# A change to a kernel

A Trainium2 kernel in raw Bass. Each change is traced through the code before it is run; then its result is given, and at the end why.

## The inputs

From the reference program:

~~~python
D_MODEL = 1024
BATCH = 1
SEQ = 512
DEPTH = 2
DEC_BATCH = 8
DEC_SEQ = 4
PAST_LEN = 1024
PAGE_SIZE = 128
M_HEADS = 4
M_HEAD_DIM = D_MODEL // 8
M_WIDTH = M_HEADS * M_HEAD_DIM
CONV_WIDTH = 4
M_CHUNK = 64
A_HEAD_DIM = 64
A_HEADS = (D_MODEL // 2) // A_HEAD_DIM
A_KV_HEADS = A_HEADS // 2
A_GROUP = A_HEADS // A_KV_HEADS
A_WIDTH = A_HEADS * A_HEAD_DIM
A_KV_WIDTH = A_KV_HEADS * A_HEAD_DIM
IDX_HEADS = 8
IDX_DIM = 64
TOPK_MAX = 256
Q_BLOCK = 128
ROPE_THETA = 10000.0
D_FF = ((8 * D_MODEL // 3 + 255) // 256) * 256
NORM_EPS = 1e-6
PROJ_SPLITS = (M_WIDTH, M_WIDTH, M_WIDTH, M_WIDTH, M_HEADS, M_HEADS,
               A_WIDTH, A_KV_WIDTH, A_KV_WIDTH, IDX_HEADS * IDX_DIM, IDX_DIM, IDX_HEADS)
D_IN = sum(PROJ_SPLITS)
MIX_WIDTH = M_WIDTH + A_WIDTH
kernel_name = "hybrid_mlstm_dsa_decoder_step"
_drawn_inputs = setup_inputs
def setup_inputs(seed: int = 0) -> dict:
    key = jax.random.key(seed)
    ks = jax.random.split(key, 24)
    n_pages = PAST_LEN // PAGE_SIZE
    n_used = DEC_BATCH * n_pages
    n_pool = n_used + n_used // 4
    def nrm(k, shape, scale=1.0):
        return scale * jax.random.normal(k, shape, jnp.float32)
    page_table = jax.random.permutation(ks[5], n_pool)[:n_used].reshape(DEC_BATCH, n_pages).astype(jnp.int32)
    b_gate = jnp.concatenate([nrm(ks[13], (DEPTH, M_HEADS), 0.1),
                              3.0 + nrm(ks[14], (DEPTH, M_HEADS), 0.5)], axis=-1)
    return {
        "x_prompt": nrm(ks[0], (BATCH, SEQ, D_MODEL)),
        "x_sample": nrm(ks[1], (DEC_BATCH, DEC_SEQ, D_MODEL)),
        "cache_k": nrm(ks[2], (DEPTH, n_pool, PAGE_SIZE, A_KV_HEADS, A_HEAD_DIM)),
        "cache_v": nrm(ks[3], (DEPTH, n_pool, PAGE_SIZE, A_KV_HEADS, A_HEAD_DIM)),
        "cache_kidx": nrm(ks[4], (DEPTH, n_pool, PAGE_SIZE, IDX_DIM)),
        "page_table": page_table,
        "state_C": nrm(ks[6], (DEPTH, DEC_BATCH, M_HEADS, M_HEAD_DIM, M_HEAD_DIM), 0.1),
        "state_n": nrm(ks[7], (DEPTH, DEC_BATCH, M_HEADS, M_HEAD_DIM), 0.1),
        "state_m": nrm(ks[8], (DEPTH, DEC_BATCH, M_HEADS)),
        "state_conv": nrm(ks[9], (DEPTH, DEC_BATCH, CONV_WIDTH - 1, 2 * M_WIDTH)),
        "g_mix": 1.0 + nrm(ks[10], (DEPTH, D_MODEL), 0.1),
        "w_in": nrm(ks[11], (DEPTH, D_MODEL, D_IN), D_MODEL ** -0.5),
        "conv_w": nrm(ks[12], (DEPTH, CONV_WIDTH, 2 * M_WIDTH), CONV_WIDTH ** -0.5),
        "b_gate": b_gate,
        "g_mout": 1.0 + nrm(ks[15], (DEPTH, M_WIDTH), 0.1),
        "g_q": 1.0 + nrm(ks[16], (DEPTH, A_HEAD_DIM), 0.1),
        "g_k": 1.0 + nrm(ks[17], (DEPTH, A_HEAD_DIM), 0.1),
        "w_out": nrm(ks[18], (DEPTH, MIX_WIDTH, D_MODEL), MIX_WIDTH ** -0.5),
        "g_ffn": 1.0 + nrm(ks[19], (DEPTH, D_MODEL), 0.1),
        "w_gate_up": nrm(ks[20], (DEPTH, D_MODEL, 2 * D_FF), D_MODEL ** -0.5),
        "w_down": nrm(ks[21], (DEPTH, D_FF, D_MODEL), D_FF ** -0.5),
    }
def setup_inputs(seed=0):
    import zlib
    import numpy as np
    out = dict(_drawn_inputs(seed))
    spreads = {}
    factors = {'g_q': 2.869}
    for name, (base, spread) in spreads.items():
        noise = np.random.default_rng([zlib.crc32(name.encode()), seed]).standard_normal(out[name].shape)
        drawn = base * np.exp(spread * noise) if base else spread * noise
        out[name] = __import__('jax').numpy.asarray(drawn.astype(out[name].dtype))
    for name, factor in factors.items():
        out[name] = (out[name] * factor).astype(out[name].dtype)
    return out
~~~

## The kernel

This version passes the check below. Parts that the changes do not touch are left out, as marked.

~~~python
from contextlib import ExitStack
import concourse.bass as bass
from concourse import mybir
F32 = mybir.dt.float32
F32R = mybir.dt.float32r
I32 = mybir.dt.int32
ACT = mybir.ActivationFunctionType
ALU = mybir.AluOpType
AX = mybir.AxisListType
P = 128
D = 1024
KT = D // P
SEQ = 512
DB, DT = 8, 4
NS = DB * DT
T = SEQ + NS
HALF = T // 2
DEPTH = 2
PAGE = 128
PAGES = 8
PAST = PAGE * PAGES
CONV_ROW = 568
POOL = DB * PAGES * 5 // 4
MH = 4
KVH, QH, IH, HD = 4, 8, 8, 64
DFF = 2816
FT = DFF // P
EPS = 1e-6
NEG = -1e30
# ... lines 30 to 36 stand in the diff
MQ, MK, MV, MO, MI, AQ, AK, IQ, IK = 0, 512, 1024, 1536, 2048, 2056, 2568, 3080, 3592
SLABS = ([("small", 0, 80)]
         + [("tok", c, 512) for c in (IQ, AQ, AK, MV, MO)]
         + [("conv", MQ, 512), ("conv", MK, 512)]
         + [("out", 0, 512), ("out", 512, 512)] + [("ffn", 256 * j, 256) for j in range(FT // 2)]
         + [("down", P * j, P) for j in range(KT)])
CONV0 = 1 + 5 * 5
OUT0 = CONV0 + 8
FFN0 = OUT0 + 8
DOWN0 = FFN0 + 2 * FT
SLOTS = {"small": 1, "tok": 5, "conv": 4, "out": 4, "ffn": 4, "down": 1}
CHUNK0 = 1
FEAT0 = CHUNK0 + 5 * KT
def slots_before(i):
    return sum(SLOTS[kind] for kind, _, _ in SLABS[:i])
STORES = 2 + DB + 1 + 2
# ... lines 53 to 59 left out
def build(nc, A, O):
    ctx = ExitStack()
    with ctx:
        def sb(name, cols, rows=P, dt=F32):
            return ctx.enter_context(nc.sbuf_tensor(name, [rows, cols], dt))
        layer_semaphores = []
        def sem(name, layer=True):
            s = ctx.enter_context(nc.semaphore(name))
            if layer:
                layer_semaphores.append(s)
# ... lines 70 to 89 left out
        s_out_done = sem("out_done")
# ... lines 91 to 103 left out
        s_stored = sem("stored")
# ... lines 105 to 110 left out
        s_kt_turned = sem("kt_turned")
# ... lines 112 to 156 left out
        s_c_sum = sem("c_sum")
# ... lines 158 to 166 left out
        s_kt_copied = sem("kt_copied")
# ... lines 168 to 170 left out
        s_s_ptc = sem("s_ptc")
# ... lines 172 to 201 left out
        s_s_num = sem("s_num")
# ... lines 203 to 206 left out
        s_num = sem("num")
        s_s_turned = sem("s_turned")
# ... lines 209 to 212 left out
        s_a_turned = sem("a_turned")
        s_sample_mask = sem("sample_mask")
        s_s_logits = sem("s_logits")
# ... lines 216 to 218 left out
        s_dve_chain = sem("dve_chain")
# ... lines 220 to 239 left out
        pages = sb("pages", DB * PAGES, 1, I32)
        with ExitStack() as mixing:
            ring, proj, xn, cq, qk2, R4 = (mixing.enter_context(nc.sbuf_tensor(name, [P, cols], F32)) for name, cols in (
                ("ring", 2 * 4096),
                ("proj", 13860),
                ("xn", KT * T),
                ("cq", KT * T),
                ("qk2", KT * T),
                ("R4", 4224)))
        ring_low, h_high, x_high, x_low, w_split_even, w_split_odd = (ctx.enter_context(nc.sbuf_tensor(name, [P, cols], F32R)) for name, cols in (
            ("ring_low", 2 * 4096), ("h_high", 13860), ("x_high", KT * T), ("x_low", KT * T), ("w_split_even", KT * T), ("w_split_odd", 4096)))
        psum = ctx.enter_context(nc.psum_tensor("psum", [P, 8 * 512], F32))
        def ps(bank, n=1):
# ... lines 253 to 259 left out
        sqv = cq[:, :].rearrange("p (k t) -> p k t", k=KT)
# ... lines 261 to 263 left out
        def conv_row(m):
            buf, at = conv_place(m)
            return buf[:, at:at + CONV_ROW]
        def conv_samples(m):
            buf, at = conv_place(m)
            return buf[:, at + 3 + SEQ:at + 571].rearrange("p (b c) -> p b c", b=DB)[:, :, 0:DT]
        g80 = proj[:, 0:400].rearrange("p (t c) -> p t c", t=5)
        qi = proj[:, 400:3600].rearrange("p (t h d) -> p t h d", t=5, h=10)
        qk = proj[:, 3600:7440].rearrange("p (t h d) -> p t h d", t=5, h=12)
        va = proj[:, 7440:8720].rearrange("p (t c) -> p t c", t=5)
        mv = proj[:, 8720:11300].rearrange("p (t h c) -> p t h c", t=5, h=MH)
        mo = proj[:, 11300:13860].rearrange("p (t c) -> p t c", t=5)
        hid = proj[:, 0:FT * T].rearrange("p (f t) -> p f t", f=FT)
        htok = proj[:, 400:2960].rearrange("p (t h d) -> p t h d", t=5, h=MH)
        kw = xn[:, 0:2560].rearrange("p (t h d) -> p t h d", t=5, h=MH)
# ... lines 279 to 285 stand in the diff
        gr = ([rawr[0:MH, T * r:T * r + T] for r in range(3)]
              + [proj[0:MH, 8720 + T * r:8720 + T * r + T] for r in range(4)])
        rm, ra = pen[0:MH, 0:T], pen[0:MH, T:2 * T]
        relu_p = R4[:, 0:1024].rearrange("p (s c) -> p s c", s=2)
        relu_s = R4[:, 0:2 * KEYS].rearrange("p (g c) -> p g c", g=2)
        ki_pages = R4[:, 2400:3424].rearrange("p (s g d) -> p s g d", s=2, g=PAGES)
        wx = R4[0:NS, 3500:3756]
        sd = [buf.rearrange("p (s t) -> p s t", s=4) for buf in (R4[:, 0:2048], ring[:, 4096:6144])]
        dtmp = R4[:, 2048:3072].rearrange("p (s t) -> p s t", s=2)
        ct = R4[:, 3072:4096].rearrange("p (s t) -> p s t", s=2)
        kmask = R4[0:NS, 3072:4096]
        wP = small[:, 0:32].rearrange("p (t h) -> p t h", t=4)
        wS = small[:, 32:96].rearrange("p (g c) -> p g c", g=2)
        qiTs = small[0:HD, 96:352].rearrange("p (b c) -> p b c", b=DB)
# ... lines 300 to 320 left out
        s_pt = [buf.rearrange("p (g c) -> p g c", g=9) for buf in (proj[:, 11824:12976], rawr[:, 0:1152])]
        s_value = (ps(7)[:, 0:256], ps(0)[:, 0:256])
        s_logit = (psum[:, 0:KEYS], psum[:, 3 * 512 - NS:3 * 512 - NS + KEYS])
        small_ss = rawr[:, 1024:1084].rearrange("p (t h) -> p t h", t=5)
        m0T = tiny[0:MH, 0:8]
        bgate = tiny[0:MH, 8:10]
        mrow = tiny[0:MH, 46:55]
        winter = tiny[0:MH, 10:42]
        decT = tiny[0:8, 42:46]
        acol = gcols[:, 0:60].rearrange("p (t q h) -> p t q h", t=5, q=3)
        def logit_parts(g, turned):
            c = NS * g
            return ((s_logit[g][:, c:c + 512], turned[:, :, 0:512]), (s_logit[g][:, c + 512:c + PAST], turned[:, :, 512:PAST]),
                    (s_logit[g][:, PAST * (1 - g):PAST * (1 - g) + NS], kTnew))
        def halves_of(buf):
# ... lines 336 to 342 stand in the diff
        def v_pages(b):
            return V_PLACE[b].rearrange("p (g c) -> p g c", g=PAGES)
        k_in = (s_kpage_in0, s_kpage_in1, s_kpage_in2, s_kpage_in3, s_kpage_in4, s_kpage_in5, s_kpage_in6, s_kpage_in7)
        v_in = (s_vpage_in0, s_vpage_in1, s_vpage_in2, s_vpage_in3, s_vpage_in4, s_vpage_in5, s_vpage_in6, s_vpage_in7)
        def sig(f):
            return rawr[:, T * (f % 2):T * (f % 2) + T].rearrange("p (h t) -> p h t", h=2)
        def w_part(f, part):
            w = (w_split_even if f % 2 == 0 else w_split_odd)[:, 2048 * part:2048 * part + 2048]
            return w.rearrange("p (k u c) -> p k u c", k=KT, u=2)
        xh = x_high[:, :].rearrange("p (k t) -> p k t", k=KT)
        xl = x_low[:, :].rearrange("p (k t) -> p k t", k=KT)
        rstd_ffn = pen[:, 0:T]
        hh = h_high[:, 0:FT * T].rearrange("p (f t) -> p f t", f=FT)
        def hid_low(f):
            buf, c = (x_high, T * f) if f < 8 else (x_low, T * (f - 8)) if f < 16 else (w_split_odd, T * (f - 16))
            return buf[:, c:c + T]
        def down_part(c, part):
            at = 512 * (c % 8) + 256 * part
            return w_split_even[:, at:at + 256]
        CHUNKS = FT // 2
        def slab_view(i):
# ... lines 364 to 367 left out
            return ring[:, base:base + nk * cols].rearrange("p (k n) -> p k n", k=nk)
# ... lines 369 to 375 left out
        def chunk_high(s, k):
            at = (11300 if s < 4 else 400) + 512 * (k % 4)
            return h_high[:, at:at + 512]
        def feature_high(m):
            at = 400 + 1024 * (m % 3)
            return h_high[:, at:at + 1024].rearrange("p (k n) -> p k n", k=KT)
# ... lines 382 to 386 left out
        def sync_layer(block, l):
            @block.sync
            def _(sp):
                w_in, w_out, w_gu, w_down = (A[n][bass.ds(l, 1), :, :] for n in ("w_in", "w_out", "w_gate_up", "w_down"))
                lay = bass.ds(l, 1)
                sp.dma_start(vec[0:32, :], A["conv_w"][lay, :, :].rearrange("a j (m p) -> (a j m) p", p=P)).then_inc(s_vec_in, 16)
                sp.dma_start(vec[32:40, :], A["g_mix"][lay, :].rearrange("a (k p) -> (a k) p", p=P)).then_inc(s_vec_in, 16)
                sp.dma_start(vec[40:48, :], A["g_ffn"][lay, :].rearrange("a (k p) -> (a k) p", p=P)).then_inc(s_vec_in, 16)
                sp.dma_start(vec[48:80, :], A["state_n"][lay, :, :, :].rearrange("a b h d -> (a b h) d")).then_inc(s_vec_in, 16)
                sp.dma_start(R4[0:24, 3072:4096], A["state_conv"][lay, :, :, :].rearrange("a b j c -> (a b j) c")).then_inc(s_vec_in, 16)
                def load_slab(i):
# ... lines 398 to 400 left out
                    if i >= 2:
                        sp.wait_ge(s_out_done, slots_before(i - 1))
# ... lines 403 to 411 left out
                def page(i):
                    return bass.ds(l * POOL + sp.value_load(pages[0:1, i:i + 1], min_val=0, max_val=POOL - 1), 1)
                def load_index_keys(b):
                    for g in range(PAGES):
                        src = A["cache_kidx"][page(b * PAGES + g), :, :].rearrange("a p d -> p (a d)")
# ... lines 417 to 419 left out
                sp.dma_start(pen[0:MH, 0:2 * T], A["gate_rows"][:, :]).then_inc(s_gate_in, 16)
                sp.dma_start(m0T, A["state_m"][lay, :, :].rearrange("a b h -> h (a b)"), allow_slow_non_contiguous=True).then_inc(s_gate_in, 16)
                sp.dma_start(bgate[:, 0:1], A["b_gate"][lay, 0:MH].rearrange("a h -> h a"), allow_slow_non_contiguous=True).then_inc(s_gate_in, 16)
                sp.dma_start(bgate[:, 1:2], A["b_gate"][lay, MH:2 * MH].rearrange("a h -> h a"), allow_slow_non_contiguous=True).then_inc(s_gate_in, 16)
                sp.dma_start(gqk[:, 0:HD], A["g_q"][lay, :].partition_broadcast(P).rearrange("p a n -> p (a n)")).then_inc(s_gate_in, 16)
                sp.dma_start(gqk[:, HD:2 * HD], A["g_k"][lay, :].partition_broadcast(P).rearrange("p a n -> p (a n)")).then_inc(s_gate_in, 16)
                sp.dma_start(gmout[:, :], A["g_mout"][lay, :].partition_broadcast(P).rearrange("p a n -> p (a n)")).then_inc(s_gate_in, 16)
# ... lines 427 to 436 left out
                load_slab(4)
                load_slab(5)
                for b in range(2, DB):
                    sp.wait_ge(s_kiturn, 2 * b - 2)
                    load_index_keys(b)
                    if b == 4:
                        load_slab(6)
                load_slab(7)
                sp.wait_ge(s_out_free, 1 + 5 * 3)
                sp.dma_start(O["v_p"][lay, 0, :, :, :].rearrange("a (t p) h d -> p (a t) (h d)", p=P), va[:, 0:4, :]).then_inc(s_kv_stored, 16)
                sp.dma_start(O["v_s"][lay, :, :, :, :].rearrange("a b t h d -> (a b t) (h d)"), va[0:NS, 4, :]).then_inc(s_kv_stored, 16)
                sp.wait_ge(s_qk_ready, 1)
                sp.dma_start(O["k_p"][lay, 0, :, :, :].rearrange("a (t p) h d -> p (a t) (h d)", p=P), qk[:, 0:4, 8:12, :].rearrange("p t h d -> p t (h d)")).then_inc(s_kv_stored, 16)
                sp.dma_start(O["k_s"][lay, :, :, :, :].rearrange("a b t h d -> (a b t) (h d)"), qk[0:NS, 4, 8:12, :].rearrange("p h d -> p (h d)")).then_inc(s_kv_stored, 16)
# ... lines 451 to 474 stand in the diff
                sp.wait_ge(s_n_new, 1)
                sp.dma_start(O["n_s"][lay, :, :, :].rearrange("a b h d -> (a b) (h d)"), nrow).then_inc(s_stored, 16)
                sp.wait_ge(s_c_copied, 1)
                sp.dma_start(O["C_p"][lay, 0, :, :, :].rearrange("a h v d -> v (a h) d"), c_end.rearrange("p (h d) -> p h d", h=MH)).then_inc(s_stored, 16)
                sp.dma_start(O["n_p"][lay, 0, :, :].rearrange("a h d -> a (h d)"), n_end).then_inc(s_stored, 16)
# ... lines 480 to 502 stand in the diff
                load_slab(9)
                for i in range(10, len(SLABS)):
                    load_slab(i)
        def pool_layer(block, l):
            @block.gpsimd
            def _(pool):
                def cast_chunk(s, k):
                    if k == 0:
                        slab_arrived(pool, 1 + s)
                    if s == 4 and k == 0:
                        pool.wait_ge(s_idx_turned, 6)
                        pool.wait_ge(s_kidx_stored, 16 * 2)
                    if k >= 4:
                        pool.wait_ge(s_w_used, 7 * s + k - 3)
                    elif k == 3 and 1 <= s < 4:
                        pool.wait_ge(s_out_done, 1 + 5 * s)
# ... lines 519 to 521 left out
                def cast_feature(m):
# ... lines 523 to 526 left out
                    elif m == 1:
                        pool.wait_ge(s_out_done, CONV0)
                    elif m >= 3:
                        pool.wait_ge(s_out_done, CONV0 + m - 2)
# ... lines 531 to 541 left out
                def copy_tails(m):
                    pool.wait_ge(s_out_free, CONV0 + m + 1)
# ... lines 544 to 564 left out
                for m in range(8):
                    low_feature(m)
                    if m == 2:
                        pool.wait_ge(s_out_free, CONV0)
# ... lines 569 to 579 left out
                                       const("blk", NS).unsqueeze(2).broadcast_to([NS, DB, P]), ALU.mult).then_inc(s_kmask_ready, 1)
                pool.wait_ge(s_ktok_copied, 5)
                pool.wait_ge(s_cq_done, 8)
                mask_keys(0)
                pool.wait_ge(s_dec_copied, 1)
                for h in range(MH):
                    pool.tensor_tensor(c0[:, :, h, :], c0[:, :, h, :], dec_bc[:, DB * h:DB * h + DB].unsqueeze(2).broadcast_to([P, DB, P]), ALU.mult)\
                        .then_inc(s_c_decayed, 1)
                for n in range(4 * MH):
                    s = n % 4
                    pool.wait_ge(s_sd, n + 1)
                    blk = sd[n // 4 % 2][:, s, P * s:P * s + P]
                    pool.affine_select(out=blk, in_=blk, compare_op=ALU.is_ge, fill=0.0, base=0,
                                       pattern=[[1, P]], channel_multiplier=-1).then_inc(s_sd_masked, 1)
# ... lines 594 to 599 stand in the diff
                chain = [0]
                def step(ins):
                    chain[0] += 1
                    ins.then_inc(s_act_chain, 1)
                    act.wait_ge(s_act_chain, chain[0])
                def norm(squares, summed, rstd_ready, out):
                    for k in range(KT):
                        if squares is s_sq2:
                            act.wait_ge(s_out_free, OUT0 + k + 1)
                        act.activation(sqv[:, k, :], xv[:, k, :], ACT.Square).then_inc(squares, 1)
                    act.wait_ge(summed, 1)
                    step(act.activation(out, ps(4, 2).rearrange("p (h t) -> p h t", h=2)[:, :, 0:HALF], ACT.Ln,
                                        bias=eps[:, :], scale=1.0 / D))
                    act.activation(out, out, ACT.Exp, scale=-0.5).then_inc(rstd_ready, 1)
                def slot(n):
                    act.wait_ge(s_out_done, n + 1)
                    return ps(2 * (n % 2), 2)
                def token_tile(s, t, parts, func=ACT.Copy):
                    r = TILES[t][1]
                    act.wait_ge(s_out_done, 1 + 5 * s + t + 1)
# ... lines 620 to 630 left out
                def conv_silu(m):
                    act.wait_ge(s_conv_z, m + 1)
                    row, new = conv_row(m), conv_samples(m)
                    act.activation(row[:, 0:SEQ], row[:, 0:SEQ], ACT.Silu)
                    act.activation(row[:, SEQ:T].rearrange("p (b t) -> p b t", b=DB), new, ACT.Silu).then_inc(s_conv_silu, 1)
                def read_conv(m):
                    src = slot(CONV0 + m).rearrange("p (h t) -> p h t", h=2)
# ... lines 638 to 767 left out
                def head_squares(h, rows, tiles):
                    if rows == P and h >= 2:
                        act.wait_ge(s_head_squared, h - 1)
                    for t in tiles:
                        at = P * (4 * (h % 2) + t if rows == P else 8 + h)
                        ins = act.activation(rawr[0:rows, at:at + P], htok[0:rows, t, h, :], ACT.Square, accum_out=hss[0:rows, t, h:h + 1])
# ... lines 774 to 794 left out
                act.wait_ge(s_c_sum, 1)
# ... lines 796 to 798 left out
                act.wait_ge(s_stored, 16 * STORES)
                for h in range(MH):
                    act.wait_ge(s_mix_turned, h + 1)
                    act.activation(mixv[:, h, :], ps(2 * (h % 2), 2)[:, 0:T], ACT.Copy).then_inc(s_mix_copied, 1)
                def copy_keys(b):
                    for i in range(4):
                        act.wait_ge(s_kt_turned, 4 * b + i + 1)
                        if b >= 2 and i == 0:
                            act.wait_ge(s_s_log, b - 1)
                        act.activation(kTb[b % 2][:, i // 2, 512 * (i % 2):512 * (i % 2) + 512], ps(5 + i % 2), ACT.Copy).then_inc(s_kt_copied, 1)
                def sample_probs(g):
                    act.wait_ge(s_s_neg, g + 1)
                    act.activation(s_prob, s_logit[g], ACT.Exp, bias=s_stat[:, g:g + 1], scale=HD ** -0.5,
                                   accum_out=s_stat[:, 2 + g:3 + g]).then_inc(s_s_exp, 1)
# ... lines 813 to 823 stand in the diff
                    act.wait_ge(s_out_done, FFN0 + 2 * f + 1)
                    if f >= 2:
                        act.wait_ge(s_up_free, f - 1)
                    act.activation(sig(f), ps(0, 2).rearrange("p (h t) -> p h t", h=2)[:, :, 0:HALF], ACT.Silu).then_inc(s_gate_silu, 1)
                act.wait_ge(s_up_free, FT)
                for f in range(FT):
                    act.activation(hid_low(f), hid[:, f, :], ACT.Copy).then_inc(s_high_copied, 1)
                act.wait_ge(s_low_ready, FT)
                act.wait_ge(s_out_done, DOWN0 + 1)
                for f in range(FT):
                    act.activation(hh[:, f, :], hid[:, f, :], ACT.Copy).then_inc(s_hid_split, 1)
        def tensor_layer(block, l):
            @block.tensor
            def _(pe):
# ... lines 838 to 845 left out
                def token_chunk(s, k, tiles=range(5)):
                    high, low = chunk_high(s, k), slab_low(1 + s)[:, k, :]
                    pe.wait_ge(s_w_low, chunk_unit(s, k) + 1)
                    for t in tiles:
# ... lines 850 to 854 left out
                        for q, (v, w) in enumerate(((xh, high), (xl, high), (xh, low))):
                            mm = pe.matmul(ps(t)[0:r, :], v[:, k, c:c + r], w, start=(k == 0 and q == 0), stop=(k == KT - 1 and q == 2))
                        if k == KT - 1:
                            mm.then_inc(s_out_done, 1)
                        elif t == 4:
                            mm.then_inc(s_w_used, 1)
                def conv_tile(m, between=None):
                    n = CONV0 + m
# ... lines 863 to 866 left out
                    for k in range(KT):
                        for q, (w, v) in enumerate(((high, xh), (high, xl), (low, xh))):
# ... lines 869 to 871 left out
                        if k == KT - 1:
                            mm.then_inc(s_out_done, 1)
                        if between is not None:
                            between(k)
                def feature_tile(i, n, c, src):
# ... lines 877 to 884 left out
                    mm.then_inc(s_out_done, 1)
                def down_tile(m):
                    out = slot(DOWN0 + m)
                    for k in range(FT):
# ... lines 889 to 894 left out
                        for q, (w, v) in enumerate(((0, hh[:, k, :]), (0, hid_low(k)), (1, hh[:, k, :]))):
# ... lines 896 to 898 left out
                        if k == FT - 1:
                            mm.then_inc(s_out_done, 1)
                        elif k % 2 == 1:
                            mm.then_inc(s_down_used, 1)
                def split_tile(f, u):
                    n = FFN0 + 2 * f + u
                    out = slot(n)
                    for k in range(KT):
# ... lines 907 to 910 left out
                        for q, (w, v) in enumerate(((0, xh), (0, xl), (1, xh))):
# ... lines 912 to 915 left out
                    mm.then_inc(s_out_done, 1)
# ... lines 917 to 932 left out
                for t, (c, r) in enumerate(TILES):
                    for k in range(KT):
                        if t == 0:
                            pe.wait_ge(s_xn_ready, k + 1)
                        for q, (v, w) in enumerate(((xh, small_high), (xl, small_high), (xh, slab_low(0)))):
                            mm = pe.matmul(out[0:r, 80 * t:80 * t + 80], v[:, k, c:c + r], w[:, k, :],
                                           start=(k == 0 and q == 0), stop=(k == KT - 1 and q == 2))
                mm.then_inc(s_out_done, 1)
# ... lines 941 to 945 left out
                for q in range(2):
                    for t, (c, r) in enumerate(TILES):
# ... lines 948 to 955 left out
                for t, (c, r) in enumerate(TILES):
                    for q, row in enumerate((0, 4, 5)):
                        pe.transpose(ps(7)[0:r, 12 * t + MH * q:12 * t + MH * q + MH], gr[row][:, c:c + r], ident[0:MH, 0:MH])
# ... lines 959 to 997 left out
                def turn_index_keys(b, hf):
                    if hf == 0:
                        pe.wait_ge(s_kipage_in0 if b % 2 == 0 else s_kipage_in1, 16 * PAGES * (b // 2 + 1))
# ... lines 1001 to 1033 left out
                def turn_pair(g):
                    if g == 0:
                        pe.wait_ge(s_out_free, CONV0)
# ... lines 1037 to 1084 left out
                pe.wait_ge(s_out_free, OUT0)
# ... lines 1086 to 1102 left out
                for g in range(9):
                    if g < 8:
# ... lines 1105 to 1107 left out
                        for i in range(4):
                            mm = pe.transpose(ps(g % 2)[:, P * i:P * i + P], c0[:, b0 + i, h, :], ident)
# ... lines 1110 to 1161 left out
                for h in range(MH):
# ... lines 1163 to 1174 left out
                    mm.then_inc(s_num, 1)
# ... lines 1176 to 1181 left out
                mm.then_inc(s_c_sum, 1)
# ... lines 1183 to 1188 left out
                mm.then_inc(s_s_turned, 1)
                def turn_out(j):
# ... lines 1191 to 1194 left out
                    mm.then_inc(s_a_turned, 1)
                turn_out(0)
                turn_out(1)
                pe.wait_ge(s_c_copied, 1)
                for h in range(MH):
                    pe.wait_ge(s_hn_ready, h + 1)
                    if h >= 2:
                        pe.wait_ge(s_mix_copied, h - 1)
                    for t, (c, r) in enumerate(TILES):
                        mm = pe.transpose(ps(2 * (h % 2), 2)[:, c:c + r], htok[0:r, t, h, :], ident[0:r, 0:r])
                    mm.then_inc(s_mix_turned, 1)
                turn_out(2)
                turn_out(3)
                pe.wait_ge(s_mix_copied, MH)
# ... lines 1209 to 1216 stand in the diff
                        for q in range(4):
                            pg = 4 * (i % 2) + q
                            mm = pe.transpose(ps(5 + i % 2)[:, P * q:P * q + P], k_pages(b)[:, pg, P * (i // 2):P * (i // 2) + P], ident)
                        mm.then_inc(s_kt_turned, 1)
                def sample_logits(b):
                    pe.wait_ge(s_kt_copied, 4 * b + 4)
                    g, r0 = b // 4, NS * (b % 4)
                    for dst, keys in logit_parts(g, kTb[b % 2])[0:2]:
                        for p in range(2):
                            mm = pe.matmul(dst[r0:r0 + NS, :], s_q[:, p, b, :], keys[:, p, :], start=(p == 0), stop=False,
                                           skip_group_check=True)
                    mm.then_inc(s_s_log, 1)
                def finish_logits(g):
                    new = logit_parts(g, kTb[0])[2][0]
                    for b in range(4 * g, 4 * g + 4):
                        for p in range(2):
                            pe.matmul(new[NS * (b % 4):NS * (b % 4) + NS, :], s_q[:, p, b, :], kTnew[:, p, :], start=(p == 0), stop=False,
                                      skip_group_check=True)
                    pe.wait_ge(s_sample_mask, 1)
                    for (dst, _), (c, w) in zip(logit_parts(g, kTb[0]), ((0, 512), (512, 512), (PAST, NS))):
                        mm = pe.matmul(dst, const("rep", NS)[:, P * g:P * g + P], pen_s[:, c:c + w], start=False, stop=True,
                                       skip_group_check=True)
# ... lines 1239 to 1245 stand in the diff
                    pe.transpose(ps(2)[0:NS, P:2 * P], s_prob[:, new:new + NS], ident).then_inc(s_s_pt, 1)
                def sample_values(b):
                    g, r0 = b // 4, NS * (b % 4)
                    pe.wait_ge(s_s_ptc, g + 1)
                    pe.wait_ge(v_in[b], 16 * PAGES)
                    out = s_value[g][r0:r0 + NS, :]
                    for pg in range(PAGES):
                        pe.matmul(out, s_pt[g][:, pg, r0:r0 + NS], v_pages(b)[:, pg, :], start=(pg == 0), stop=False)
# ... lines 1254 to 1271 stand in the diff
                    sample_values(b)
                for g in range(2):
                    pe.wait_ge(s_s_rows_ready, g + 1)
                    for p in range(2):
                        mm = pe.transpose(ps(1)[:, P * (2 * g + p):P * (2 * g + p) + P], s_rows[g][:, P * p:P * p + P], ident)
                mm.then_inc(s_s_rows_turned, 1)
                pe.wait_ge(s_mix_ready, 1)
                for m in range(8):
                    feature_tile(8 + m // 4, OUT0 + m, P * (m % 4), mixv)
                    if m >= 2:
                        sum_squares(s_sq2, m - 2)
                sum_squares(s_sq2, KT - 2)
                sum_squares(s_sq2, KT - 1).then_inc(s_sum2, 1)
# ... lines 1285 to 1291 left out
        def vector_layer(block, l):
            @block.vector
            def _(dve):
# ... lines 1295 to 1299 left out
                def spread(ap, shape, at):
                    return ap.unsqueeze(at).broadcast_to(shape)
# ... lines 1302 to 1323 left out
                def rope(buf, h0, nh, tmp):
                    for tiles, r in ((slice(0, 4), P), (slice(4, 5), NS)):
                        nt = 4 if r == P else 1
                        a = buf[0:r, tiles, h0:h0 + nh, 0:32]
                        b = buf[0:r, tiles, h0:h0 + nh, 32:64]
# ... lines 1329 to 1354 left out
                def seqs(row):
                    return row[:, SEQ:T].rearrange("p (b t) -> p b t", b=DB)
# ... lines 1357 to 1376 left out
                def norm_heads(h0, h1, part, out):
# ... lines 1378 to 1380 left out
                    for t, (_, r) in enumerate(TILES):
# ... lines 1382 to 1388 left out
                    for t, (_, r) in enumerate(TILES):
# ... lines 1390 to 1432 left out
                def taps(m, js):
                    row, r_ = conv_row(m), raw[m]
                    if js[0] == 0:
                        dve.wait_ge(s_out_free, CONV0 + m + 1)
                    for j in js:
                        w = vT[:, 8 * j + m:8 * j + m + 1]
                        if j == 0:
                            ins = dve.tensor_scalar(row, r_[:, j:j + CONV_ROW], w, None, ALU.mult)
                        else:
                            ins = dve.scalar_tensor_tensor(out=row, in0=r_[:, j:j + CONV_ROW], scalar=w, in1=row, op0=ALU.mult, op1=ALU.add)
# ... lines 1443 to 1480 left out
                for t, (_, r) in enumerate(TILES):
                    dve.wait_ge(s_ktok_turned, t + 1)
                    if t == 0:
                        dve.wait_ge(s_out_done, OUT0)
                    dve.tensor_tensor(kw[0:r, t, :, :], ps(2 + t % 2)[0:r, :].rearrange("p (h d) -> p h d", h=MH),
                                      columns(t, r, 2).unsqueeze(2).broadcast_to([r, MH, P]), ALU.mult).then_inc(s_ktok_copied, 1)
                for _ in range(PICKS_TURN):
# ... lines 1488 to 1517 left out
                def add_memories(h):
                    dve.wait_ge(s_c_decayed, h + 1)
                    dve.wait_ge(s_u_sum, h + 1)
                    dve.tensor_tensor(c0[:, :, h, :], c0[:, :, h, :], ps(6, 2).rearrange("p (b d) -> p b d", b=DB), ALU.add).then_inc(s_c_new, 1)
# ... lines 1522 to 1528 left out
                def values(h):
                    dve.wait_ge(s_num, h + 1)
# ... lines 1531 to 1538 left out
                for n in range(4 * MH):
# ... lines 1540 to 1544 left out
                    if s == 0 and h >= 2:
                        dve.wait_ge(s_num, h - 1)
                    dve.scalar_tensor_tensor(out=sd[h % 2][:, s, P * s:SEQ], in0=dtmp[:, n % 2, P * s:SEQ], scalar=P ** -0.5,
                                             in1=ps(2 + n % 2)[:, 0:SEQ - P * s], op0=ALU.mult, op1=ALU.mult).then_inc(s_sd, 1)
                    if n in PICKS_MEM:
# ... lines 1550 to 1563 left out
                dve.wait_ge(s_s_turned, 1)
# ... lines 1565 to 1579 left out
                dve.wait_ge(s_stored, 16 * STORES)
                for j in range(4):
                    dve.wait_ge(s_a_turned, j + 1)
                    dve.tensor_copy(mixv[:, 4:8, P * j:P * j + P], ps(4 + j % 2).rearrange("p (f t) -> p f t", f=4)).then_inc(s_a_copied, 1)
                for _ in range(TOPK_S // 8 - PICKS_CONV - PICKS_TURN - len(PICKS_MEM)):
# ... lines 1585 to 1601 left out
                def halves(n):
                    dve.wait_ge(s_out_done, n + 1)
# ... lines 1604 to 1615 left out
                for m in range(KT):
                    v = xv[:, m, :].rearrange("p (h t) -> p h t", h=2)
                    dve.tensor_tensor(v, v, halves(OUT0 + m), ALU.add).then_inc(s_out_free, 1)
                split_weights(0)
                dve.wait_ge(s_out_free, OUT0 + KT)
# ... lines 1621 to 1631 left out
                def split_down(c):
# ... lines 1633 to 1635 left out
                    if c >= 8:
                        m, k = (c - 8) // CHUNKS, (c - 8) % CHUNKS
                        if k == CHUNKS - 1:
                            dve.wait_ge(s_out_done, DOWN0 + m + 2)
# ... lines 1640 to 1658 left out
        with nc.Block() as block:
            @block.sync
            def _(sp):
                sp.dma_start(con[:, :], A["consts"][:, :]).then_inc(s_x_in, 16)
                sp.dma_start(xtok[:, 0:4, :], A["x_prompt"][0, :, :].rearrange("(t p) d -> p t d", p=P)).then_inc(s_x_in, 16)
                sp.dma_start(xtok[0:NS, 4, :], A["x_sample"][:, :, :].rearrange("b t d -> (b t) d")).then_inc(s_x_in, 16)
                sp.dma_start(pages[:, :], A["page_table"][:, :].rearrange("(a b) g -> a (b g)", a=1)).then_inc(s_x_in, 16)
            @block.tensor
            def _(pe):
                pe.wait_ge(s_x_in, 64)
                for k in range(KT):
                    if k >= 4:
                        pe.wait_ge(s_x_copied, k - 3)
                    for t, (c, r) in enumerate(TILES):
                        mm = pe.transpose(ps(2 * (k % 4), 2)[:, c:c + r], xtok[0:r, t, P * k:P * k + P], ident[0:r, 0:r])
                    mm.then_inc(s_x_turned, 1)
            @block.vector
            def _(dve):
                dve.memset(eps[:, :], EPS)
                for k in range(KT):
                    dve.wait_ge(s_x_turned, k + 1)
                    dve.tensor_copy(xv[:, k, :], ps(2 * (k % 4), 2)[:, 0:T]).then_inc(s_x_copied, 1)
                dve.wait_ge(s_x_copied, KT)
        with nc.Fori(0, DEPTH) as l:
            with nc.Block() as layer:
                sync_layer(layer, l)
                pool_layer(layer, l)
                act_layer(layer, l)
                tensor_layer(layer, l)
                vector_layer(layer, l)
            nc.all_engine_barrier()
            clearers = (nc.sync, nc.scalar, nc.vector, nc.tensor, nc.gpsimd)
            for i, s in enumerate(layer_semaphores):
                clearers[i % len(clearers)].sem_clear(s)
            nc.all_engine_barrier()
        with nc.Block() as block:
            @block.tensor
            def _(pe):
                for t, (c, r) in enumerate(TILES):
                    if t >= 4:
                        pe.wait_ge(s_x_copied, KT + t - 3)
                    for k in range(KT):
                        mm = pe.transpose(ps(2 * (t % 4), 2)[0:r, P * k:P * k + P], xv[:, k, c:c + r], ident)
                    mm.then_inc(s_x_turned, 1)
            @block.vector
            def _(dve):
                for t, (c, r) in enumerate(TILES):
                    dve.wait_ge(s_x_turned, KT + t + 1)
                    dve.tensor_copy(xtok[0:r, t, :], ps(2 * (t % 4), 2)[0:r, :]).then_inc(s_x_copied, 1)
            @block.sync
            def _(sp):
                for t, (c, r) in enumerate(TILES):
# ... lines 1711 to 1719 left out
_INS = ["x_prompt", "x_sample", "cache_k", "cache_v", "cache_kidx", "page_table", "state_C", "state_n", "state_m", "state_conv",
        "g_mix", "w_in", "conv_w", "b_gate", "g_mout", "g_q", "g_k", "w_out", "g_ffn", "w_gate_up", "w_down"]
def _constants():
# ... lines 1723 to 1736 left out
    row = np.arange(NS)
    same = row[:, None] // DT == row[None, :] // DT
    put("bcm", (same & (row[:, None] <= row[None, :])).astype(np.float32))
    put("newpen", np.where(same & (row[None, :] <= row[:, None]), 0.0, NEG))
    put("blk", (row[:, None] // DT == np.arange(DB)[None, :]).astype(np.float32))
    wide = np.arange(2 * P)
    put("rep", ((wide[None, :] // NS == row[:, None] // DT) & (wide[None, :] % DT == row[:, None] % DT)).astype(np.float32))
# ... lines 1744 to 1750 left out
def kernel(**inputs):
# ... lines 1752 to 1756 left out
    for n in ("cache_k", "cache_v"):
        data[n] = data[n].reshape(DEPTH * POOL, PAGE, KVH * HD)
    data["cache_kidx"] = data["cache_kidx"].reshape(DEPTH * POOL, PAGE, HD)
    data["consts"], data["gate_rows"] = _constants()
    arrays, A, O = {}, {}, {}
    for n, a in data.items():
        arrays[f"in_{n}_dram"] = a
        A[n] = nc.dram_tensor(f"in_{n}_dram", a.shape, mybir.dt.from_np(a.dtype), kind="ExternalInput").ap()
    for n, shape in _OUTS:
        O[n] = nc.dram_tensor(f"out_{n}_dram", shape, F32, kind="ExternalOutput").ap()
    build(nc, A, O)
    r = run_bass_kernel_spmd(nc, [arrays], core_ids=[0])
    return tuple(r.results[0][f"out_{n}_dram"] for n, _ in _OUTS)
~~~

## The check

Each version is built for the chip and then run in the instruction-level simulator with its race detector on. The run must end, and the outputs must be finite and agree with the reference within bounds. A version can fail by a data race, a semaphore race, a deadlock, NaN or inf, wrong values, a read of memory that it has not written, or a refusal by the build. The simulator fills memory that was never written with NaN and refuses most reads of bytes that still belong to an earlier tile. The race detector takes semaphore waits and drains, with what follows from them, as order. Queue order serves between TensorE's matmuls and transposes, except in the row-tile case below; on another engine it does not order a compute instruction's write after an earlier compute instruction's read, whatever the distance. It also counts as data races, when nothing orders them, two engines on one PSUM bank and 32-partition quadrant, reads included; two matmuls from different row tiles of one tiling mode into one bank and quadrant; and two Pool instructions in which different Q7 cores both read or both write the same 16 partitions, the cores being counted from each operand's start partition. A wait on an engine's compute instruction covers its earlier compute instructions. Most reads of SBUF or PSUM bytes last written under another tensor's name are refused, padding included.

## Change 1, to the kernel above

~~~diff
--- before.py
+++ after.py
@@ -30,7 +30,7 @@
 GONE = -3e38
 KEYS = PAST + NS
 TOPK_P, TOPK_S = 128, 256
-PICKS_CONV, PICKS_TURN, PICKS_MEM = 12, 6, range(1, 16, 2)
+PICKS_CONV, PICKS_TURN, PICKS_MEM = 12, 2, range(3, 16, 4)
 AP_STEPS = 6
 AP_LAG = 3
 TILES = [(0, P), (P, P), (2 * P, P), (3 * P, P), (SEQ, NS)]
@@ -279,7 +279,7 @@
         raw = [rawr[:, 576 * (m % 3):576 * (m % 3) + 576] for m in range(8)]
         qiT = qk2[:, 0:2048].rearrange("p (g t) -> p g t", g=4)
         kiTb = qk2[0:HD, 2048:4096].rearrange("p (s c) -> p s c", s=2)
-        c0 = cq[:, 0:4096].rearrange("p (b h d) -> p b h d", b=DB, h=MH)
+        c0 = ring[:, 0:4096].rearrange("p (b h d) -> p b h d", b=DB, h=MH)
         qT = qk2[:, 0:2048].rearrange("p (g t) -> p g t", g=4)
         kT2 = x[:, 0:1024].rearrange("p (g t) -> p g t", g=2)
         penv = pen[:, :].rearrange("p (j s) -> p j s", j=3)
@@ -336,7 +336,7 @@
             return [buf[:, c:c + 2048] for c in (0, 2048)]
         (first0, first1), (cq0, cq1), (qk0, qk1) = (halves_of(buf) for buf in (ring[:, 0:4096], cq, qk2))
         spare0, spare1 = proj[:, 5392:7440], proj[:, 3344:5392]
-        K_PLACE = (first0, first1, cq0, cq1, spare0, qk0, cq0, first0)
+        K_PLACE = (cq0, cq1, first0, first1, spare0, qk0, cq0, first0)
         V_PLACE = halves_of(ring[:, 4096:8192]) + halves_of(R4) + [spare1, qk1, cq1, spare0]
         def k_pages(b):
             return K_PLACE[b].rearrange("p (g c) -> p g c", g=PAGES)
@@ -451,24 +451,22 @@
                 sp.wait_ge(s_gate_rows_ready, 1)
                 sp.dma_start(O["m_p"][lay, 0, :].rearrange("a h -> h a"), mrow[:, 0:1], allow_slow_non_contiguous=True).then_inc(s_kv_stored, 16)
                 sp.dma_start(O["m_s"][lay, :, :].rearrange("a b h -> h (a b)"), mrow[:, 1:9], allow_slow_non_contiguous=True).then_inc(s_kv_stored, 16)
-                sp.wait_ge(s_out_done, OUT0)
+                sp.wait_ge(s_out_done, CONV0 + 4)
                 for b in range(DB):
                     sp.dma_start(c0[:, b, :, :], A["state_C"][lay, b, :, :, :].rearrange("a h v d -> v (a h) d")).then_inc(s_c0_in, 16)
+                sp.wait_ge(s_out_done, OUT0)
                 sp.dma_start(nrow, A["state_n"][lay, :, :, :].rearrange("a b h d -> (a b) (h d)")).then_inc(s_c0_in, 16)
-                def load_pages(b, names):
+                def load_keys(b):
                     for g in range(PAGES):
-                        at = page(b * PAGES + g)
-                        for name in names:
-                            buf, sem = (k_pages(b), k_in[b]) if name == "cache_k" else (v_pages(b), v_in[b])
-                            sp.dma_start(buf[:, g, :], A[name][at, :, :].rearrange("a p d -> p (a d)")).then_inc(sem, 16)
-                def load_both(b):
-                    load_pages(b, ("cache_k", "cache_v"))
+                        sp.dma_start(k_pages(b)[:, g, :], A["cache_k"][page(b * PAGES + g), :, :].rearrange("a p d -> p (a d)")).then_inc(k_in[b], 16)
+                load_keys(0)
+                load_keys(1)
+                for g in range(PAGES):
+                    sp.dma_start(v_pages(1)[:, g, :], A["cache_v"][page(PAGES + g), :, :].rearrange("a p d -> p (a d)")).then_inc(v_in[1], 16)
+                load_keys(5)
                 sp.wait_ge(s_tail_copied, 1)
                 sp.dma_start(O["conv_p"][lay, 0, :, :].rearrange("a j c -> (a j) c"), tail_rows[0:3, :]).then_inc(s_stored, 16)
                 sp.dma_start(O["conv_s"][lay, :, :, :].rearrange("a b j c -> (a b j) c"), tail_rows[3:27, :]).then_inc(s_stored, 16)
-                load_pages(0, ("cache_k",))
-                load_pages(1, ("cache_k", "cache_v"))
-                load_pages(5, ("cache_k",))
                 sp.wait_ge(s_c_new, MH)
                 for b in range(DB):
                     sp.dma_start(O["C_s"][lay, b, :, :, :].rearrange("a h v d -> v (a h) d"), c0[:, b, :, :]).then_inc(s_stored, 16)
@@ -480,23 +478,16 @@
                 sp.wait_ge(s_stored, 16 * STORES)
                 sp.wait_ge(s_kv_stored, 16 * 6)
                 sp.wait_ge(s_kidx_stored, 16 * 2)
-                load_pages(2, ("cache_k",))
-                load_pages(3, ("cache_k",))
+                load_keys(2)
+                load_keys(3)
                 sp.wait_ge(s_a_turned, 4)
-                load_pages(4, ("cache_k",))
-                load_pages(0, ("cache_v",))
-                load_pages(2, ("cache_v",))
-                load_pages(3, ("cache_v",))
-                load_pages(4, ("cache_v",))
-                load_pages(5, ("cache_v",))
+                load_keys(4)
                 sp.wait_ge(s_kt_turned, 4)
-                load_pages(7, ("cache_k",))
-                sp.wait_ge(s_kt_turned, 4 * 4)
-                load_both(6)
+                load_keys(6)
+                sp.wait_ge(s_kt_turned, 4 * 3)
+                load_keys(7)
                 sp.wait_ge(s_x_spilled, 16)
                 sp.dma_start(x[:, :], x_spill).then_inc(s_x_back, 16)
-                sp.wait_ge(s_kt_turned, 4 * 5)
-                load_pages(7, ("cache_v",))
                 sp.wait_ge(s_kt_turned, 4 * DB)
                 load_slab(8)
                 sp.wait_ge(s_s_pv, 2)
@@ -594,6 +585,24 @@
                     if s == 3 and n < 4 * MH - 1:
                         pool.wait_ge(s_u_sum, n // 4 + 1)
                         mask_keys(n // 4 + 1)
+                def load_values(b):
+                    for g in range(PAGES):
+                        row = pool.value_load(pages[0:1, b * PAGES + g:b * PAGES + g + 1], min_val=0, max_val=POOL - 1)
+                        pool.dma_start(v_pages(b)[:, g, :], A["cache_v"][bass.ds(l * POOL + row, 1), :, :].rearrange("a p d -> p (a d)")).then_inc(v_in[b], 16)
+                pool.wait_ge(s_num, MH)
+                load_values(0)
+                pool.wait_ge(s_c_sum, 1)
+                load_values(5)
+                pool.wait_ge(s_stored, 16 * STORES)
+                load_values(2)
+                load_values(3)
+                pool.wait_ge(s_a_turned, 4)
+                pool.wait_ge(s_s_turned, 1)
+                load_values(4)
+                pool.wait_ge(s_kt_turned, 4 * 2)
+                load_values(6)
+                pool.wait_ge(s_kt_turned, 4 * 5)
+                load_values(7)
         def act_layer(block, l):
             @block.scalar
             def _(act):
@@ -813,11 +822,15 @@
                     act.wait_ge(s_s_pt, g + 1)
                     act.activation(s_pt[g][:, 0:8, :].rearrange("p g c -> p (g c)"), ps(5, 2), ACT.Copy)
                     act.activation(s_pt[g][0:NS, 8, :], ps(2)[0:NS, P:2 * P], ACT.Copy).then_inc(s_s_ptc, 1)
-                for b in range(6):
-                    copy_keys(b)
-                sample_probs(0)
+                copy_keys(0)
+                copy_keys(1)
+                copy_keys(2)
+                copy_keys(3)
+                copy_keys(4)
+                copy_keys(5)
                 copy_keys(6)
                 copy_keys(7)
+                sample_probs(0)
                 sample_probs(1)
                 norm(s_sq2, s_sum2, s_rstd2, rstd_ffn.rearrange("p (h t) -> p h t", h=2))
                 for f in range(FT):
@@ -1209,8 +1222,6 @@
                 pe.wait_ge(s_s_q_ready, 1)
                 def turn_keys(b):
                     pe.wait_ge(k_in[b], 16 * PAGES)
-                    if b == 6:
-                        pe.wait_ge(s_s_ptc, 1)
                     for i in range(4):
                         if 4 * b + i >= 2:
                             pe.wait_ge(s_kt_copied, 4 * b + i - 1)
@@ -1239,7 +1250,7 @@
                     mm.then_inc(s_s_logits, 1)
                 def turn_probs(g):
                     pe.wait_ge(s_s_exp, g + 1)
-                    pe.wait_ge(s_kt_copied, 24 if g == 0 else 32)
+                    pe.wait_ge(s_kt_copied, 4 * DB)
                     for i in range(8):
                         pe.transpose(ps(5, 2)[:, P * i:P * i + P], s_prob[:, NS * g + P * i:NS * g + P * i + P], ident)
                     new = PAST * (1 - g)
@@ -1254,18 +1265,14 @@
                     pe.matmul(out, s_pt[g][0:NS, 8, r0:r0 + NS], va[0:NS, 4, :], start=False, stop=True).then_inc(s_s_pv, 1)
                 pe.wait_ge(s_a_copied, 4)
                 turn_keys(0)
-                for b in range(5):
-                    turn_keys(b + 1)
+                for b in range(DB):
+                    if b + 1 < DB:
+                        turn_keys(b + 1)
                     sample_logits(b)
-                    if b == 3:
+                    if b == 5:
                         finish_logits(0)
+                finish_logits(1)
                 turn_probs(0)
-                sample_logits(5)
-                turn_keys(6)
-                turn_keys(7)
-                sample_logits(6)
-                sample_logits(7)
-                finish_logits(1)
                 for b in range(DB):
                     if b == 4:
                         turn_probs(1)
~~~

### Trace

1. Hunks in order.
- `PICKS_TURN` 6→2, `PICKS_MEM` from 8 entries to 4: moves top-k rounds on the Vector queue.
- `c0`: from `cq[:, 0:4096]` to `ring[:, 0:4096]`.
- `K_PLACE`: pages 0, 1 to cq0, cq1; pages 2, 3 to first0, first1.
- Sync: `c0` loads after `s_out_done` ≥ CONV0+4; K0, K1, V1, K5 after OUT0 and before `s_tail_copied`; the other V loads leave this queue; the K6 and K7 waits change.
- Pool: `load_values` for 0, 5, 2, 3, 4, 6, 7, behind their waits, one for 2 and 3 together.
- Scalar: `sample_probs(0)` moves from after `copy_keys(5)` to after `copy_keys(7)`.
- Tensor: the `s_s_ptc` wait at b == 6 goes; `turn_probs` waits `4 * DB`; `finish_logits(0)` at b == 5; `finish_logits(1)` comes before `turn_probs(0)`.

2. Pick counts. TOPK_S // 8 = 32. Before: 12+6+8 = 26 with 6 left over. After: 12+2+4 (n = 3, 7, 11, 15) = 18 with 14 left over. The last loop is computed from the constants, so the total stays 32.

3. Is `ring[:, 0:4096]` free for `c0` at CONV0+4? CONV0 = 26, so the wait is for 30. `slots_before(7)` = 1+25+4 = 30, hence slab 6, the even half, is consumed. Slab 7 lies in the other half. The next slab in the even half is 8, loaded only after `s_kt_turned` 32. `sd[1]` is `ring[:, 4096:6144]`, disjoint. K2 and K3 overwrite `c0` after `s_stored` 16 * STORES, which counts the C_s stores. The placement holds on the printed lines.

4. K0 and K1 in cq0 and cq1 wait for OUT0, the same wait under which the old `c0` overwrote those columns. K5 in `qk2[:, 0:2048]` used to wait for `s_tail_copied` and now waits only for OUT0. `qT` lies there. Its readers are in lines left out, and `between(k)` is called after the OUT0 increment of the last tile, so an attention read behind it is possible. The deciding lines are not printed, so this stays open.

5. Reuse by K6 and K7. K6 goes to cq0 (K0's place) after `s_kt_turned` 4: page 0 is fully turned. K7 goes to first0 (K2's place) after 12: pages 0, 1 and 2 turned. V6 goes to cq1 (K1) after 8, V7 to spare0 (K4) after 20. Each matches the four increments per page in `turn_keys`.

6. Pool loads. V0 in `ring[:, 4096:6144]` is behind `s_num` 4, so the last `sd[1]` read by `values` matmuls is done. V2 and V3 cover all of R4 up to 4096. `s_num` 4 covers `sd[0]`; `s_stored` implies `s_c_new` 4 and thus the `kmask` matmuls. `dtmp` is read by the instruction that increments `s_sd`, which the Pool loop waits for up to 16. V4 waits for `s_a_turned` 4 and `s_s_turned`. V5 in qk1 waits for `s_c_sum`; the readers of qk1 are not printed.

7. Could the two DMA queues deadlock with TensorE? `turn_keys(b+1)` runs before `sample_logits(b)`. K6 needs turned 4, K7 needs 12, both reached by pages 0 to 2, which need no later value. V pages are first needed in `sample_values`, after all keys are turned; V7's wait for 20 is met earlier. `copy_keys(b)` for b ≥ 2 waits `s_s_log` b−1: for b = 7 that is 6, given by `sample_logits(5)`, issued before `turn_keys(7)`'s copies are needed by TensorE in `sample_logits(7)`. `turn_keys(7)` itself waits for `s_kt_copied` up to 30. That is copy i = 1 of page 7; it needs `s_s_log` 6, and at trip b = 6 `sample_logits(5)` has been issued. No cycle.

8. PSUM banks of the sample logits. `s_logit[0]` = `psum[:, 0:1056]`: banks 0, 1 and columns 0:32 of bank 2. `s_logit[1]` begins at 3·512−32 = 1504 and runs to 2560: columns 480:512 of bank 2, then banks 3 and 4. The new-key part for g = 1 is `s_logit[1][:, 0:32]` = `psum[:, 1504:1536]`, in bank 2. Both groups therefore share bank 2 in all four quadrants, since b % 4 gives rows 0, 32, 64, 96.

9. Accumulation in that shared bank. `finish_logits(0)` opens and closes its bank 2 group at b == 5. `finish_logits(1)` starts with `start=(p == 0)`, which clears bits but not data, so group 0's values survive. `turn_probs` writes `ps(2)[0:NS, P:2 * P]`, disjoint columns, after both groups are closed. Values are sound.

10. Who reads bank 2 while `finish_logits(1)` writes it? The reader is `act.activation(s_prob, s_logit[g], ACT.Exp, ...)` with g = 0, over 1056 columns and 128 partitions, bank 2 included. In the old order TensorE ran `turn_probs(0)`, with `pe.wait_ge(s_s_exp, 1)`, before `finish_logits(1)`, so the Exp had finished. In the new order TensorE runs, for b = 7, `sample_logits(7)` with `s_kt_copied` 32, then `finish_logits(1)`. Its only wait is `pe.wait_ge(s_sample_mask, 1)`, already met by `finish_logits(0)`. `pe.wait_ge(s_s_exp, g + 1)` comes only afterwards in `turn_probs(0)`.

11. Does anything else order them? The Scalar queue issues `sample_probs(0)` right after `copy_keys(7)`, whose last increment makes `s_kt_copied` 32. TensorE's wait for 32 covers Scalar work up to that copy, not the Exp behind it. In the other direction, the Exp waits for `s_s_neg` 1. The Vector lines that set it are not printed, but the old order needed `s_s_neg` 1 and `s_s_exp` 1 before `finish_logits(1)` was issued, and no Vector line changes there, so `s_s_neg` 1 cannot depend on the second logits. The Exp of group 0 and the group 1 matmuls into bank 2 are thus unordered both ways.

12. Is that a fault though the columns differ (0:32 against 480:512)? The Trainium skill's "PSUM — Partial Sum Buffer" says that two engines on one bank and quadrant collide even at disjoint columns, a TensorE write against a ScalarE read included. The check counts it as a race.

13. Remaining places. `turn_probs(0)` uses banks 5 and 6 after all 32 key copies, safe. `sample_values` for g = 0 writes bank 7, and `s_value[1]` in bank 0 follows `s_s_exp` through `turn_probs(1)`. Nothing more turns up.

14. Weighing. The bank 2 conflict rests on printed lines and holds on every schedule as a missing order; K5 over `qT` is only a possibility and would be the same class. No hang, value error or refusal is seen ahead of it. The forecast is a data race: the Scalar Exp of `s_logit[0]` against TensorE's `finish_logits(1)` in PSUM bank 2.

Verdict before the run: it fails with a data race (chance of passing: 4 in 100).

### Result

The version failed with a data race.

~~~text
PsumBankConflict: PSUM bank conflict (core 0): PE WRITE(psum) and the earlier DVE READ(psum) both use PSUM bank 2, partitions 0-31, and nothing orders them: the earlier instruction is DVE instruction #577 and engine PE is only synchronized with DVE instructions through #576.
Prior Instruction I-11933 : DVE TensorReduce wait:S[s_logits]>=1 out=[dt.float32@small_set+356:[[400, 128], [1, 1]]] in=[dt.float32@psum_set:[[4096, 128], [1, 1056]]] op=AluOpType.max axis=AxisListType.X  update:S[dve_chain]++1
Current Instruction I-7110 :  PE Matmult out=[dt.float32@psum_set+1504:[[4096, 32], [1, 32]]] in=[dt.float32@small_set:[[400, 128], [1, 32]], dt.float32@kiT_set+128:[[512, 128], [1, 32]]] start_tensor_calc=True stop_tensor_calc=False tile_size=(128, 32) tile_position=(0, 0) 
  F
~~~

## Trying a fix

The message sets the DVE TensorReduce, behind `S[s_logits]>=1`, reading 1056 columns of group 0's logits from PSUM, against a PE Matmult writing 32 columns at offset 1504. Both use bank 2. PE knows DVE only through #576; the reduction is #577. Steps 8 to 11 found the bank and the writer but named the Scalar Exp; the reported reader comes before it. The change's `finish_logits(1)` line, placed ahead of `turn_probs(0)`, lost that call's `s_s_exp` wait. It also brings further conflicts: the bank 2 transpose of `turn_probs(0)` and Scalar's copy of `ps(2)[0:NS, P:2 * P]` can both meet DVE's likely reduction of group 1. The dropped `s_s_ptc` wait had guarded the copy. A repair can finish group 0's transposes and copies before `finish_logits(1)`; an `s_s_exp` wait alone would leave both.

~~~diff
--- before.py
+++ after.py
@@ -1272,6 +1272,7 @@
                     if b == 5:
                         finish_logits(0)
+                turn_probs(0)
+                pe.wait_ge(s_s_ptc, 1)
                 finish_logits(1)
-                turn_probs(0)
                 for b in range(DB):
                     if b == 4:
~~~

`s_s_exp` 1 follows `s_s_neg` 1, which likely follows the reduction, so `turn_probs(0)` comes after both readers. `s_s_ptc` 1 puts Scalar's bank 2 copy before the second logits. No cycle appears: group 0's Exp needs `finish_logits(0)` and the key copies, and Scalar's copy needs `s_s_pt` 1, all issued earlier. Remaining risk lies in the page loads on the Pool queue and in left-out readers of their places; much of that had already run when the message came. Chance of passing: 80 in 100.

The patched version failed with a semaphore race.

~~~text
SemaphoreRace: Pool (I-12610) drains, which waits for semaphore $108 vpage_in0 to reach 256, the software DGE's count for the DMAs it queued on it, but the semaphore is at 128 after being decremented or cleared without a dma_reset: on hardware Pool is still waiting (dma_reset the semaphore before clearing it).
~~~

### A second try, on top of the first

The first try's bank 2 conflict no longer shows; a second fault that it hid does. The message concerns `vpage_in0` at Pool's drain. Eight page loads at 16 make 128 per layer, and over `DEPTH` = 2 the software DGE counts 256. The layer loop's `sem_clear` returns the semaphore to 0 between layers, so it holds only 128. The change brought this in with `pool.dma_start` in `load_values`; the same slip applies to pages 2 to 7 there, whereas page 1 is loaded by Sync. A repair must keep cleared semaphores off the software DGE or reset its count. Scalar issues through the hardware DGE, so the loads stay off both the Sync and Pool queues. Its existing waits on `s_c_sum`, `s_stored` and `s_kt_turned` order them; page 4 gets two more waits.

~~~diff
--- before.py
+++ after.py
@@ -586,22 +586,4 @@
                         pool.wait_ge(s_u_sum, n // 4 + 1)
                         mask_keys(n // 4 + 1)
-                def load_values(b):
-                    for g in range(PAGES):
-                        row = pool.value_load(pages[0:1, b * PAGES + g:b * PAGES + g + 1], min_val=0, max_val=POOL - 1)
-                        pool.dma_start(v_pages(b)[:, g, :], A["cache_v"][bass.ds(l * POOL + row, 1), :, :].rearrange("a p d -> p (a d)")).then_inc(v_in[b], 16)
-                pool.wait_ge(s_num, MH)
-                load_values(0)
-                pool.wait_ge(s_c_sum, 1)
-                load_values(5)
-                pool.wait_ge(s_stored, 16 * STORES)
-                load_values(2)
-                load_values(3)
-                pool.wait_ge(s_a_turned, 4)
-                pool.wait_ge(s_s_turned, 1)
-                load_values(4)
-                pool.wait_ge(s_kt_turned, 4 * 2)
-                load_values(6)
-                pool.wait_ge(s_kt_turned, 4 * 5)
-                load_values(7)
         def act_layer(block, l):
             @block.scalar
@@ -621,4 +603,8 @@
                                         bias=eps[:, :], scale=1.0 / D))
                     act.activation(out, out, ACT.Exp, scale=-0.5).then_inc(rstd_ready, 1)
+                def load_values(b):
+                    for g in range(PAGES):
+                        row = act.value_load(pages[0:1, b * PAGES + g:b * PAGES + g + 1], min_val=0, max_val=POOL - 1)
+                        act.dma_start(v_pages(b)[:, g, :], A["cache_v"][bass.ds(l * POOL + row, 1), :, :].rearrange("a p d -> p (a d)")).then_inc(v_in[b], 16)
                 def slot(n):
                     act.wait_ge(s_out_done, n + 1)
@@ -803,11 +789,18 @@
                 ins.then_inc(s_hrstd, 1)
                 act.wait_ge(s_c_sum, 1)
+                load_values(0)
+                load_values(5)
                 act.activation(c_end, ps(2), ACT.Copy)
                 act.activation(n_end, ps(3)[0:1, :], ACT.Copy).then_inc(s_c_copied, 1)
                 act.wait_ge(s_c_new, MH)
                 act.wait_ge(s_stored, 16 * STORES)
+                load_values(2)
+                load_values(3)
                 for h in range(MH):
                     act.wait_ge(s_mix_turned, h + 1)
                     act.activation(mixv[:, h, :], ps(2 * (h % 2), 2)[:, 0:T], ACT.Copy).then_inc(s_mix_copied, 1)
+                act.wait_ge(s_a_turned, 4)
+                act.wait_ge(s_s_turned, 1)
+                load_values(4)
                 def copy_keys(b):
                     for i in range(4):
@@ -825,7 +818,9 @@
                 copy_keys(0)
                 copy_keys(1)
+                load_values(6)
                 copy_keys(2)
                 copy_keys(3)
                 copy_keys(4)
+                load_values(7)
                 copy_keys(5)
                 copy_keys(6)
~~~

No software DGE count remains on the `v_in` semaphores, and each page still gives 128 per layer. `s_c_sum` follows `s_num` on TensorE; `copy_keys(1)` waits for 8 turned groups and `copy_keys(4)` for 20, the counts Pool waited for. The `s_a_turned` wait needs no later Scalar work on the printed lines. Risks are a left-out Pool or Scalar access that only Pool's queue ordered, and the build's acceptance of page lookups on Scalar. Chance of passing: 77 in 100.

The patched version passed the check.

The run confirms both patches together; the first without the second had ended in the semaphore race, the second was not run without the first, and the patched version was not run on a chip. The patches cure both faults, and the `s_s_ptc` wait guards Scalar's bank 2 copy. A little order is spare: value page 0 now waits for `s_c_sum`, where Pool waited only for `s_num`. Two parts of the change are given up: `finish_logits(1)` before `turn_probs(0)`, and issuing value pages from Pool. They stay off the Sync queue, page 1 apart. That group 0's Exp follows the Vector max rested on left-out lines, as the try's "likely" says.

## Why change 1 failed

The deciding rule stands in the check and in the Trainium skill's "PSUM — Partial Sum Buffer": two engines on one bank and quadrant collide even at disjoint columns. Before the change, `turn_probs(0)` with its `s_s_exp` wait and the `s_s_ptc` wait at b == 6 both stood ahead of `finish_logits(1)`. A chip would be exposed to the collision error and wrong reads when the accesses overlap (not run).

The second rule is in the second message: a semaphore that counts software DGE DMAs, when it is cleared without a `dma_reset` and then used for more of them, leaves Pool's drain waiting, here for a total over both layers. Before the change, the printed value loads were issued by Sync, so the software DGE kept no count for them.

The trace in hindsight. Right, and by the real cause: steps 8 to 12 find bank 2 shared and `finish_logits(1)` freed from `s_s_exp`.

Step 10 is false in "The reader is `act.activation(...)`": the Vector max reads all 1056 columns too, and it is the reader that the message names. The Exp is unordered by the same missing wait, though the run stopped before showing it. Step 13 is false where it gives `turn_probs(0)` only banks 5 and 6 and finds nothing more: that call also writes `ps(2)[0:NS, P:2 * P]` in bank 2. In the failing order no printed wait orders that write against a Vector max of `s_logit[1]`, whose first 32 columns are in bank 2; the lines of that max are left out. Scalar's Exp of `s_logit[1]` is ordered behind the write by `act.wait_ge(s_s_pt, g + 1)` in `sample_probs(0)`.

Steps 6 and 7 check places and waits of the Pool loads, but the trace does not ask how the `v_in` semaphores are cleared once their DMAs are on Pool; the second run failed there, so step 14's "No hang, value error or refusal is seen ahead of it" left a semaphore race behind it unseen.

Step 4's doubt, K5 over `qT`, rested on left-out lines; the patched version keeps that load and passes, so the check has no objection. Step 11's inference about `s_s_neg` also rested on left-out Vector lines, and the patched version passes with it.

To carry over. When a PE block that writes PSUM moves ahead of one that waited on another engine, list every read and write by Vector and Scalar of each bank and quadrant that it writes, including a bank that two tensors share at disjoint columns, and find the wait that orders each, before or after. When a DMA moves to Pool, also check how its semaphore is cleared.
